# Transformer trunk with masked attention, gated retention and squared-ReLU feed-forward layers

A Trainium2 kernel in raw Bass, and a series of changes to it. Each change is traced through the code, then its result is given.

The trunk runs `DEPTH` layers, each with a norm, value projections, a loop over `PAIRS` for attention and retention, gates, an output projection, a second norm and a feed-forward loop over `CH`. The sync queue loads fp32 weight units into two `raw` slots, the scalar engine copies each to `w_hi`, GPSIMD writes the remainder to `w_lo`, and PE sums three products per tile in PSUM. The vector and scalar engines empty the PSUM banks and do the softmax, rotary, retention and norm arithmetic between matmuls, with GPSIMD taking the rotary cosine products. Counting semaphores, several with a starting credit, order every hand-over between engines and every reuse of a slot or bank. At the end PE transposes `x` into `sc` and `pt`, the scalar engine copies each block to one half of `stage`, and the sync queue stores it.

## The inputs

The reference program's inputs, by name, type and shape:

~~~text
x: float32 [1, 512, 1024]
mix_norm: float32 [2, 1024]
w_in: float32 [2, 1024, 9728]
w_a: float32 [2, 512, 1024]
w_b: float32 [2, 1024, 1024]
w_o: float32 [2, 1024, 1024]
ffn_norm: float32 [2, 1024]
w_up: float32 [2, 1024, 4096]
w_down: float32 [2, 4096, 1024]
final_norm: float32 [1024]
~~~

## The kernel

This version passes the check below. Parts that the changes do not touch are left out, as marked.

~~~python
from contextlib import ExitStack
import concourse.bass as bass
from concourse import mybir
P = 128
F32 = mybir.dt.float32
F32R = mybir.dt.float32r
BF16 = mybir.dt.bfloat16
ALU = mybir.AluOpType
ACT = mybir.ActivationFunctionType
EPS = 1e-6
SHUFFLE = [(i + 8 if i < 8 else i - 8) if i < 16 else i for i in range(32)]
UNIT_CREDIT = 2
MM_CREDIT = 4
BANK_CREDIT = 1
def trunk(nc, a):
    S = a["x"].shape[1]
    D = a["x"].shape[2]
    DEPTH = a["w_in"].shape[0]
    KT = D // P
    TB = S // P
    FF = a["w_up"].shape[2]
    GROUPS, PAIRS = 3, 4
    DH = 64
    A_W = GROUPS * PAIRS * P
    RH, RV = 4, 256
    AW = PAIRS * P
    KA = AW // P
    CH = FF // D
    COL_QR = 3 * A_W
    COL_VR = COL_QR + 2 * RH * P
    COL_GR = COL_VR + RH * RV
    COL_GA = COL_GR + RH * RV
    COL_GB = COL_GA + D
    V_U, P_U, G_U, O_U, M_U = 2, 6, 4, 2, 8
# ... lines 35 to 39 left out
    LU = M0 + CH * M_U
    LQ = LU - P0
    with ExitStack() as ctx:
        def sb(name, shape, dt):
            return ctx.enter_context(nc.sbuf_tensor(name, shape, dt))
        def ps(name, cols):
            return ctx.enter_context(nc.psum_tensor(name, [P, cols], F32))
        def sem(name):
            return ctx.enter_context(nc.semaphore(name))
# ... lines 49 to 60 left out
        ones_r = sb("ones_r", [P, P], F32)
        gains = sb("gains", [P, 2 * DEPTH + 1, KT], F32)
        gain = sb("gain", [P, 2, KT], F32)
        eps = sb("eps", [P, 1], F32)
# ... lines 65 to 67 left out
        def at(scope, name, shape, dt):
            off = top.get(scope, zone0)
            n = 2 if dt == BF16 else 4
            for d in shape[1:]:
                n *= d
            top[scope] = off + -(-n // 32) * 32
            return nc.alloc_sbuf_tensor_at(name, shape, dt, offset=off)
        z = at("P", "z", [P, KT, S], F32)
        yA = at("P", "yA", [P, KA, S], F32)
        vA = at("P", "vA", [P, TB, A_W], F32)
        qk = at("P", "qk", [P, 2 * GROUPS, S], F32)
        qkR = at("P", "qkR", [P, 2, S], F32)
        vR = at("P", "vR", [P, TB, RV], F32)
        ST = at("P", "ST", [P, sum(range(1, TB + 1)) * P], F32)
# ... lines 82 to 100 left out
        u_hi, u_lo = z_hi, z_lo
        top["N"] = pad
        ssum = at("N", "ssum", [P, S], F32)
        sq = at("N", "sq", [P, 2, S], F32)
        std = at("N", "std", [P, S], F32)
        hn = at("N", "hn", [P, 2, S], F32)
        relu = at("N", "relu", [P, 2, S], F32)
        relu2 = at("N", "relu2", [P, 2, S], F32)
        x_nat = at("X", "x_nat", [P, TB, D], F32)
        mask_in = at("X", "mask_in", [P, TB, S + 2 * P], F32)
        stage = at("Y", "stage", [P, 2, D], F32)
        for k_, v_ in top.items():
            assert v_ <= nc.sbuf_usable_end, (k_, v_, nc.sbuf_usable_end)
        pj = [ps(f"pj{i}", S) for i in range(2)]
        sc = ps("sc", 2 * S)
        pt = ps("pt", 2 * S)
        yo = ps("yo", S)
        rb = ps("rb", S)
        vbank = [sc[:, 0:S], sc[:, S:2 * S], pt[:, 0:S], pt[:, S:2 * S]]
        const_in = sem("const_in")
        const_set = sem("const_set")
        mask_set = sem("mask_set")
        x_in = sem("x_in")
        x_turned = sem("x_turned")
        x_init = sem("x_init")
        gain_set = sem("gain_set")
        landed = [sem(f"landed{i}") for i in range(2)]
        hi_done = sem("hi_done")
        lo_done = sem("lo_done")
        mm_done = sem("mm_done")
        bank_free = [sem(f"bank_free{i}") for i in range(2)]
# ... lines 132 to 139 left out
        v_done = sem("v_done")
        v_out = sem("v_out")
        rot_swap = sem("rot_swap")
        rot_sin = sem("rot_sin")
# ... lines 144 to 151 left out
        att_rden = sem("att_rden")
        att_y = sem("att_y")
        y_turned = sem("y_turned")
        y_out = sem("y_out")
        decay_in = sem("decay_in")
        st_mm = sem("st_mm")
        st_out = sem("st_out")
        ret_mm = sem("ret_mm")
        ret_sq = sem("ret_sq")
        ret_out = sem("ret_out")
        ret_sum = sem("ret_sum")
        ret_mean = sem("ret_mean")
# ... lines 164 to 172 left out
        merged = sem("merged")
        m_hi_done = sem("m_hi_done")
        m_ready = sem("m_ready")
        relu2_done = sem("relu2_done")
        u_hi_done = sem("u_hi_done")
        u_ready = sem("u_ready")
        f_done = sem("f_done")
        f_turned = sem("f_turned")
        f_staged = sem("f_staged")
        out_done = [sem(f"out_done{i}") for i in range(2)]
        st0 = [sum(S - P * i for i in range(j)) for j in range(TB)]
        def by_residue(v):
            return v.rearrange("p (m r) -> p r m", r=4)
        block = ctx.enter_context(nc.Block())
        w_in_t = a["w_in"].rearrange("l (k p) (t c) -> l p k t c", p=P, c=P)
        w_in_u = a["w_in"].rearrange("l (k p) (t c) -> l p k t c", p=P, c=2 * P)
        w_in_v = a["w_in"].rearrange("l (k p) (t c) -> l p k t c", p=P, c=4 * P)
        w_a_u = a["w_a"].rearrange("l (k p) (t c) -> l p k t c", p=P, c=2 * P)
        w_b_u = a["w_b"].rearrange("l (k p) (t c) -> l p k t c", p=P, c=2 * P)
        w_o_u = a["w_o"].rearrange("l (k p) (t c) -> l p k t c", p=P, c=2 * P)
        w_up_u = a["w_up"].rearrange("l (k p) (t c) -> l p k t c", p=P, c=2 * P)
        w_down_u = a["w_down"].rearrange("l (f k p) (t c) -> l p f k t c", p=P, k=KT, c=2 * P)
        @block.sync
        def _(sp):
            sp.dma_start(x_nat[:], a["x"].rearrange("b (t p) d -> p (b t) d", p=P)).then_inc(x_in, 16)
            for dst, name in ((ident, "ident"), (cosA, "cosA"), (sinA, "sinA"), (cosR, "cosR"), (sinR, "sinR"),
                              (mask_in, "mask"), (gains, "gains")):
                sp.dma_start(dst[:], a[name]).then_inc(const_in, 16)
            def load(n, s, halves):
                sp.wait_ge(lo_done, n - 2 + 1 + UNIT_CREDIT)
                for dst, src in halves:
                    sp.dma_start(dst, src).then_inc(landed[s], 16)
            def tiles(s, v, t0, t1):
                d = raw[s][:].rearrange("p (k o c) -> p k o c", o=2, c=P)
                return [(d[:, :, 0, :], v[:, :, t0, :]), (d[:, :, 1, :], v[:, :, t1, :])]
            def cols(s, v, t, kt=KT):
                d = raw[s][:].rearrange("p (k c) -> p k c", k=KT)
                m = kt // 2
                return [(d[:, 0:m, :], v[:, 0:m, t, :]), (d[:, m:kt, :], v[:, m:kt, t, :])]
            with sp.Fori(0, DEPTH) as l:
                with sp.Fori(0, GROUPS) as g:
                    for u in range(V_U):
                        d = raw[u][:].rearrange("p (k c) -> p k c", k=4)
                        load(l * LU + V0 + g * V_U + u, u,
                             [(d[:, m:m + 2, :], w_in_v[l, :, 4 * u + m:4 * u + m + 2, 2 * GROUPS + g, :])
                              for m in (0, 2)])
                with sp.Fori(0, PAIRS) as i:
                    n = l * LU + P0 + i * P_U
                    for g in range(GROUPS):
                        load(n + g, g % 2, tiles(g % 2, w_in_t[l], PAIRS * g + i, PAIRS * (GROUPS + g) + i))
                    load(n + 3, 1, tiles(1, w_in_t[l], COL_QR // P + i, COL_QR // P + RH + i))
                    load(n + 4, 0, cols(0, w_in_u[l], COL_VR // 256 + i))
                    sp.wait_ge(st_out, (l * PAIRS + i) * TB + 1)
                    sp.dma_start(decay[:], a["decay"][i]).then_inc(decay_in, 16)
                    load(n + 5, 1, cols(1, w_in_u[l], COL_GR // 256 + i))
                with sp.Fori(0, 4) as p:
                    n = l * LU + G0 + p * G_U
                    load(n + 0, 0, cols(0, w_in_u[l], COL_GA // 256 + p))
                    load(n + 1, 1, cols(1, w_in_u[l], COL_GB // 256 + p))
                    load(n + 2, 0, cols(0, w_b_u[l], p))
                    load(n + 3, 1, cols(1, w_a_u[l], p, KA))
                with sp.Fori(0, 2) as i:
                    for u in range(O_U):
                        load(l * LU + O0 + i * O_U + u, u, cols(u, w_o_u[l], 2 * i + u))
                with sp.Fori(0, CH) as c:
                    n = l * LU + M0 + c * M_U
                    for u in range(4):
                        load(n + u, u % 2, cols(u % 2, w_up_u[l], 4 * c + u))
                    for u in range(4):
                        load(n + 4 + u, u % 2, cols(u % 2, w_down_u[l, :, c], u))
            sp.wait_ge(lo_done, DEPTH * LU - 1 + UNIT_CREDIT)
            sp.sem_inc(landed[0], 32)
            out_v = a["out"].rearrange("b (t p) d -> (b t) p d", p=P)
            for b in range(TB):
                sp.wait_ge(f_staged, b + 1)
                sp.dma_start(out_v[b], stage[:, b % 2, :]).then_inc(out_done[b % 2], 16)
            for s in out_done:
                sp.wait_ge(s, 16 * TB // 2)
        @block.scalar
        def _(act):
            act.wait_ge(const_set, 3)
            def split_unit(half, n, s):
                act.wait_ge(landed[s], half * 32 + 32)
                act.wait_ge(mm_done, n * 2 - 2 + MM_CREDIT)
                nc.scalar.copy(w_hi[s][:], raw[s][:]).then_inc(hi_done, 1)
            def ahead(l, base, per, i, u):
                k = u + 1
                split_unit(l * (LU // 2) + base // 2 + i * (per // 2) + k // 2, l * LU + base + i * per + k, k % 2)
            def banks(l, base, per, i, u):
                return l * LQ + base - P0 + i * per + u
            def norm(J, after):
                act.wait_ge(x_init, KT)
                for o in range(2):
                    act.wait_ge(bank_free[o], after + BANK_CREDIT)
                for k in range(KT):
                    if k >= 2:
                        act.wait_ge(sum_done, J * (KT - 1) + max(k - 2, 1))
                    nc.scalar.activation(sq[:, k % 2, :], x[:, k, :], ACT.Square).then_inc(sq_done, 1)
                act.wait_ge(mean_done, J + 1)
                nc.scalar.activation(std[:], rb[:], ACT.Sqrt, bias=eps[:]).then_inc(std_done, 1)
            def norm_hi(J):
                for k in range(KT):
                    act.wait_ge(hn_done, J * KT + k + 1)
                    nc.scalar.copy(h_hi[:, k, :], hn[:, k % 2, :]).then_inc(h_hi_done, 1)
            act.wait_ge(landed[0], 32)
            nc.scalar.copy(w_hi[0][:], raw[0][:]).then_inc(hi_done, 1)
            with act.Fori(0, DEPTH) as l:
                norm(2 * l, l * LQ)
                norm_hi(2 * l)
                with act.Fori(0, GROUPS) as g:
                    for u in range(V_U):
                        ahead(l, V0, V_U, g, u)
                with act.Fori(0, PAIRS) as i:
                    J = l * PAIRS + i
                    n = l * LU + P0 + i * P_U
                    q = banks(l, P0, P_U, i, 0)
                    def tile(u, o):
                        act.wait_ge(mm_done, (n + u) * 2 + o + 1 + MM_CREDIT)
                    def rot_in(u, o):
                        t = 2 * u + o
                        tile(u, o)
                        act.wait_ge(rot_out, J * 8 + t + 1)
                        if u < GROUPS:
                            nc.scalar.copy(rot[0][:], pj[o][:]).then_inc(bank_free[o], 1)
                        else:
                            nc.scalar.copy(rot[0][:], pj[o][:])
                            nc.scalar.copy(swp[0:64, :], pj[o][64:128, :])
                            nc.scalar.copy(swp[64:128, :], pj[o][0:64, :]).then_inc(bank_free[o], 1)
                    def exp(b):
                        act.wait_ge(att_masked, J * 8 + b + 1)
                        nc.scalar.activation(prob[0][:], prob[0][:], ACT.Exp, scale=-1.0,
                                             bias=nmax[:, b % 2:b % 2 + 1],
                                             accum_out=den[:, b:b + 1]).then_inc(att_exp, 1)
                    def probT_out(b):
                        act.wait_ge(att_turned, J * 8 + b + 1)
                        if b >= 1:
                            act.wait_ge(att_pv, J * 8 + b)
                        nc.scalar.copy(probT[:], pt[:, 0:S + 2 * P]).then_inc(att_probT, 1)
                    for u in range(GROUPS):
                        ahead(l, P0, P_U, i, u)
                        rot_in(u, 0)
# ... lines 314 to 327 left out
                    def vR_out(o):
                        tile(4, o)
                        if o == 0:
                            act.wait_ge(ret_mm, J * 2 + 1 + 1)
                        nc.scalar.copy(vR[:, 2 * o:2 * o + 2, :].rearrange("p b c -> p (b c)"),
                                       pj[o][:]).then_inc(bank_free[o], 1)
                    vR_out(0)
                    probT_out(4)
                    exp(5)
                    probT_out(5)
                    exp(6)
                    ahead(l, P0, P_U, i, 5)
                    vR_out(1)
                    probT_out(6)
                    exp(7)
                    probT_out(7)
                    def ret_square(e):
                        act.wait_ge(ret_out, J * 2 + e + 1)
                        nc.scalar.activation(sqR[e], rb[:],
                                             ACT.Square).then_inc(ret_sq, 1)
                    def gate_exp(o):
                        tile(5, o)
                        nc.scalar.activation(silu[:, o, :], pj[o][:], ACT.Exp, scale=-1.0).then_inc(sig_exp, 1)
                    sqR = [probT[:, 0:S], rot[0][:]]
                    act.wait_ge(att_pv, J * 8 + 8)
                    ret_square(0)
                    gate_exp(0)
# ... lines 355 to 365 left out
                with act.Fori(0, 4) as p:
                    J = l * 4 + p
# ... lines 368 to 380 left out
                with act.Fori(0, CH) as c:
                    J = l * CH + c
# ... lines 383 to 388 left out
                            nc.scalar.activation(relu[:, o, :], pj[o][:], ACT.Relu).then_inc(bank_free[o], 1)
                            act.wait_ge(relu2_done, J * 8 + t + 1)
                            nc.scalar.copy(u_hi[:, t, :], relu2[:, o, :]).then_inc(u_hi_done, 1)
                    for u in range(4, 8):
                        ahead(l, M0, M_U, c, u)
            norm(2 * DEPTH, DEPTH * LQ)
            for b in range(TB):
                act.wait_ge(f_turned, b + 1)
                if b >= 2:
                    act.wait_ge(out_done[b % 2], 16 * (b // 2))
                nc.scalar.copy(stage[:, b % 2, :], (sc, pt)[b % 2][:]).then_inc(f_staged, 1)
        @block.gpsimd
        def _(pool):
            nc.gpsimd.memset(ones_d[:], 1.0 / D).then_inc(const_set, 1)
            nc.gpsimd.memset(ones_r[:], 1.0 / RV).then_inc(const_set, 1)
            nc.gpsimd.memset(eps[:], EPS).then_inc(const_set, 1)
            pool.sem_inc(lo_done, UNIT_CREDIT)
            def lo(n, s):
                pool.wait_ge(hi_done, n + 1)
                nc.gpsimd.tensor_tensor(w_lo[s][:], raw[s][:], w_hi[s][:], ALU.subtract).then_inc(lo_done, 1)
            lo(0, 0)
            pool.wait_ge(const_in, 16 * 7)
            with pool.Fori(0, DEPTH) as l:
                with pool.Fori(0, GROUPS) as g:
                    for u in range(V_U):
                        lo(l * LU + V0 + g * V_U + u + 1, (u + 1) % 2)
                with pool.Fori(0, PAIRS) as i:
                    J = l * PAIRS + i
                    n = l * LU + P0 + i * P_U
                    q = l * LQ + i * P_U
                    for u in range(P_U):
                        lo(n + u + 1, (u + 1) % 2)
                        for o in range(2 if u < 4 else 0):
                            pool.wait_ge(bank_free[o], q + u + 1 + BANK_CREDIT)
                            pool.wait_ge(rot_out, J * 8 + 2 * u + o + 1)
                            nc.gpsimd.tensor_tensor(rcos[:], rot[0][:], (cosA if u < 3 else cosR)[:],
                                                    ALU.mult).then_inc(rot_cos, 1)
                with pool.Fori(0, (LU - G0) // 2) as j:
                    for u in range(2):
                        lo(l * LU + G0 + 2 * j + u + 1, (u + 1) % 2)
        @block.vector
        def _(dve):
            for s in bank_free:
                dve.sem_inc(s, BANK_CREDIT)
            dve.sem_inc(rot_out, 1)
            dve.sem_inc(y_out, 1)
            dve.sem_inc(ret_std, 1)
            dve.sem_inc(st_out, 1)
            dve.sem_inc(v_out, TB)
            dve.sem_inc(m_ready, 2)
            dve.wait_ge(const_in, 16 * 7)
            nc.vector.tensor_copy(mask[:], mask_in[:]).then_inc(mask_set, 1)
            for k in range(KT):
                dve.wait_ge(x_turned, k + 1)
                nc.vector.tensor_copy(x[:, k, :], pj[k % 2][:]).then_inc(x_init, 1)
            def norm(J):
                for k in range(1, KT):
                    dve.wait_ge(sq_done, J * KT + k + 1)
                    if k > 1:
                        dve.wait_ge(sum_done, J * (KT - 1) + k - 1)
                    nc.vector.tensor_tensor(ssum[:], sq[:, 0, :] if k == 1 else ssum[:], sq[:, k % 2, :],
                                            ALU.add).then_inc(sum_done, 1)
                dve.wait_ge(std_done, J + 1)
                nc.vector.reciprocal(std[:], std[:]).then_inc(rstd_done, 1)
                dve.wait_ge(rstd_done, J + 1)
            def norm_h(J, which):
                def scaled(k):
                    if k >= 2:
                        dve.wait_ge(h_ready, J * KT + k - 1)
                    nc.vector.scalar_tensor_tensor(out=hn[:, k % 2, :], in0=x[:, k, :],
                                                   scalar=gain[:, which, k:k + 1], in1=std[:],
                                                   op0=ALU.mult, op1=ALU.mult).then_inc(hn_done, 1)
# ... lines 461 to 467 left out
            with dve.Fori(0, DEPTH) as l:
                nc.vector.tensor_scalar(gain[:].rearrange("p w k -> p (w k)"),
                                        gains[:, bass.ds(l * 2, 2), :].rearrange("p w k -> p (w k)"), 1.0, None,
                                        ALU.mult).then_inc(gain_set, 1)
                norm(2 * l)
                dve.wait_ge(gain_set, l + 1)
                norm_h(2 * l, 0)
                with dve.Fori(0, GROUPS) as g:
                    J = l * GROUPS + g
                    for b in range(TB):
                        if b < TB - 1:
                            dve.wait_ge(v_done, J * (TB - 1) + b + 1)
                        else:
                            dve.wait_ge(mm_done, (l * LU + V0 + g * V_U + 2) * 2 + MM_CREDIT)
                        nc.vector.tensor_scalar(vA[:, b, bass.ds(g * 512, 512)], vbank[b], 1.0, None,
                                                ALU.mult).then_inc(v_out, 1)
                with dve.Fori(0, PAIRS) as i:
                    J = l * PAIRS + i
                    n = l * LU + P0 + i * P_U
                    q = l * LQ + i * P_U
                    def rotary(u, o):
                        t = 2 * u + o
                        dve.wait_ge(bank_free[o], q + u + 1 + BANK_CREDIT)
                        if u < GROUPS:
                            nc.vector.memset(tick[:], 0.0)
                            nc.vector.stream_shuffle(swp[:], rot[0][:], SHUFFLE).then_inc(rot_swap, 1)
                            dve.wait_ge(rot_swap, J * 6 + t + 1)
                        nc.vector.tensor_tensor(swp[:], swp[:], (sinA if u < GROUPS else sinR)[:],
                                                ALU.mult).then_inc(rot_sin, 1)
                        dve.wait_ge(rot_sin, J * 8 + t + 1)
                        dve.wait_ge(rot_cos, J * 8 + t + 1)
                        if u < GROUPS:
                            nc.vector.tensor_tensor(qk[:, t, :].rearrange("p (r m) -> p r m", r=4),
                                                    by_residue(rcos[:]), by_residue(swp[:]),
                                                    ALU.add).then_inc(rot_out, 1)
                        else:
                            nc.vector.tensor_tensor(qkR[:, o, :], rcos[:], swp[:], ALU.add).then_inc(rot_out, 1)
                    def masked(b):
                        if b == 0:
                            dve.wait_ge(mask_set, 1)
                        dve.wait_ge(att_qk, J * 8 + b + 1)
                        if b >= 1:
                            dve.wait_ge(att_turned, J * 8 + b)
                        nc.vector.memset(tick[:], 0.0)
                        nc.vector.tensor_tensor_reduce(
                            out=prob[0][:], in0=sc[:, 0:S + 2 * P], in1=mask[:, b // 2, :],
                            scale=-(DH ** -0.5), scalar=3e38, op0=ALU.add, op1=ALU.min,
                            accum_out=nmax[:, b % 2:b % 2 + 1]).then_inc(att_masked, 1)
                    def y_block(b):
                        dve.wait_ge(att_exp, J * 8 + b + 1)
                        nc.vector.reciprocal(rden[:, b:b + 1], den[:, b:b + 1]).then_inc(att_rden, 1)
                        dve.wait_ge(att_pv, J * 8 + b + 1)
                        dve.wait_ge(att_rden, J * 8 + b + 1)
                        c = (b % 2) * DH
                        nc.vector.tensor_scalar(ysb[:, b // 2, c:c + DH],
                                                yo[:, (b // 2) * P + c:(b // 2) * P + c + DH],
                                                rden[:, b:b + 1], None, ALU.mult).then_inc(att_y, 1)
                    def st_decayed(j):
                        dve.wait_ge(st_mm, J * TB + j + 1)
                        w = S - j * P
                        if j == 0:
                            dve.wait_ge(decay_in, J * 16 + 16)
                        nc.vector.tensor_tensor(ST[:, st0[j]:st0[j] + w], rb[:, 0:w], decay[:, 0:w],
                                                ALU.mult).then_inc(st_out, 1)
                    def ret_copy(e):
                        dve.wait_ge(ret_mm, J * 2 + e + 1 + 2)
                        nc.vector.tensor_scalar(z[:, bass.ds(2 * i + e, 1), :].rearrange("p k s -> p (k s)"),
                                                rb[:], 1.0, None, ALU.mult).then_inc(ret_out, 1)
                    def silu_gate(o):
                        dve.wait_ge(sig_exp, J * 2 + o + 1)
                        nc.vector.tensor_scalar(silu[:, o, :], silu[:, o, :], 1.0, None, ALU.add).then_inc(sig_add, 1)
                        dve.wait_ge(sig_add, J * 2 + o + 1)
                        nc.vector.reciprocal(silu[:, o, :], silu[:, o, :]).then_inc(sig_rec, 1)
                        dve.wait_ge(sig_rec, J * 2 + o + 1)
                        nc.vector.tensor_tensor(silu[:, o, :], pj[o][:], silu[:, o, :],
                                                ALU.mult).then_inc(bank_free[o], 1)
# ... lines 544 to 586 left out
                with dve.Fori(0, 4) as p:
                    J = l * 4 + p
# ... lines 589 to 614 left out
                with dve.Fori(0, CH) as c:
                    J = l * CH + c
# ... lines 617 to 639 left out
        def _(pe):
# ... lines 641 to 645 left out
            for k in range(KT):
                if k >= 2:
                    pe.wait_ge(x_init, k - 1)
                for b in range(TB):
                    last = nc.tensor.transpose(pj[k % 2][:, b * P:(b + 1) * P], x_nat[:, b, k * P:(k + 1) * P],
                                               ident[:])
                last.then_inc(x_turned, 1)
            pe.wait_ge(x_init, KT)
            def mean(J):
                pe.wait_ge(sum_done, (J + 1) * (KT - 1))
                nc.tensor.matmul(rb[:], ones_d[:], ssum[:], start=True, stop=True).then_inc(mean_done, 1)
            def weights(n):
                pe.wait_ge(lo_done, n + 1 + UNIT_CREDIT)
            def three(out, s, wc, acts, first, last):
                nc.tensor.matmul(out, w_hi[s][:, wc], acts[0], start=first, stop=False)
                nc.tensor.matmul(out, w_hi[s][:, wc], acts[1], start=False, stop=False)
                return nc.tensor.matmul(out, w_lo[s][:, wc], acts[0], start=False, stop=last)
            def tile_half(s, o, acts, ks, kt=KT, ready=None):
                for k in ks:
                    if ready:
                        ready(k)
                    mm = three(pj[o][:], s, slice(k * 256 + o * P, k * 256 + o * P + P),
                               (acts[0][:, k, :], acts[1][:, k, :]), k == 0, k == kt - 1)
                if ks[-1] == kt - 1:
                    mm.then_inc(mm_done, 1)
            def unit(n, q, s, acts, kt=KT, ready=None):
                weights(n)
                for o in range(2):
                    pe.wait_ge(bank_free[o], q + BANK_CREDIT)
                    tile_half(s, o, acts, range(kt), kt, ready if o == 0 else None)
            h = (h_hi, h_lo)
            with pe.Fori(0, DEPTH) as l:
                mean(2 * l)
                with pe.Fori(0, GROUPS) as g:
                    J = l * GROUPS + g
                    for u in range(V_U):
                        weights(l * LU + V0 + g * V_U + u)
                        for kk in range(4):
# ... lines 684 to 686 left out
                            for b in range(TB):
                                if k == 0:
                                    pe.wait_ge(v_out, J * TB + b + 1)
                                hh, hl = by_residue(h_hi[:, k, :])[:, b], by_residue(h_lo[:, k, :])[:, b]
                                nc.tensor.matmul(vbank[b], hh, w_hi[u][:, w], start=(k == 0), stop=False)
                                nc.tensor.matmul(vbank[b], hh, w_lo[u][:, w], start=False, stop=False)
                                mm = nc.tensor.matmul(vbank[b], hl, w_hi[u][:, w], start=False, stop=(k == KT - 1))
                                if k == KT - 1 and b < TB - 1:
                                    mm.then_inc(v_done, 1)
                        mm.then_inc(mm_done, 2)
                with pe.Fori(0, PAIRS) as i:
                    J = l * PAIRS + i
                    n = l * LU + P0 + i * P_U
                    q = l * LQ + i * P_U
                    off = [[pe.snap(i * P + (g * AW + hh * DH)) for hh in range(2)] for g in range(GROUPS)]
                    def scores(b):
                        r, rows = b // 2, slice((b % 2) * DH, (b % 2) * DH + DH)
                        if b == 0:
                            pe.wait_ge(rot_out, J * 8 + 6 + 1)
                            pe.wait_ge(v_out, l * GROUPS * TB + (GROUPS + 1) * TB)
                        else:
                            pe.wait_ge(att_masked, J * 8 + b)
                        Q = slice(r * P, r * P + P)
                        nc.tensor.matmul(sc[:, 0:S], qk[rows, 0, Q], qk[rows, 1, :], start=True, stop=True)
                        nc.tensor.matmul(sc[:, S:S + P], qk[rows, 2, Q], qk[rows, 3, Q], start=True, stop=True)
                        nc.tensor.matmul(sc[:, S + P:S + 2 * P], qk[rows, 4, Q], qk[rows, 5, Q],
                                         start=True, stop=True).then_inc(att_qk, 1)
                    def turn(b):
                        pe.wait_ge(att_exp, J * 8 + b + 1)
                        if b >= 1:
                            pe.wait_ge(att_probT, J * 8 + b)
                        for j in range(TB + 2):
                            mm = nc.tensor.transpose(pt[:, j * P:(j + 1) * P], prob[0][:, j * P:(j + 1) * P], ident[:])
                        mm.then_inc(att_turned, 1)
                    def values(b):
                        r, hh = b // 2, b % 2
                        out = yo[:, r * P + hh * DH:r * P + hh * DH + DH]
                        if b == 0:
                            pe.wait_ge(y_out, J + 1)
                        else:
                            pe.wait_ge(att_y, J * 8 + b)
                        pe.wait_ge(att_probT, J * 8 + b + 1)
                        for j in range(TB + 2):
                            blk, g = (j, 0) if j < TB else (r, j - TB + 1)
                            mm = nc.tensor.matmul(out, probT[:, j * P:(j + 1) * P],
                                                  vA[:, blk, bass.ds(off[g][hh], DH)],
                                                  start=(j == 0), stop=(j == TB + 1))
                        mm.then_inc(att_pv, 1)
                    def st(j):
                        if j == 0:
                            pe.wait_ge(rot_out, J * 8 + 8 + 1)
                            pe.wait_ge(ret_std, J + 1)
                        else:
                            pe.wait_ge(st_out, J * TB + j + 1)
                        nc.tensor.matmul(rb[:, 0:S - j * P], qkR[:, 1, j * P:(j + 1) * P], qkR[:, 0, j * P:S],
                                         start=True, stop=True).then_inc(st_mm, 1)
                    def ret(e):
                        if e == 0:
                            pe.wait_ge(st_out, J * TB + TB + 1)
                            for o in range(2):
                                pe.wait_ge(bank_free[o], q + 5 + BANK_CREDIT)
                        else:
                            pe.wait_ge(ret_out, J * 2 + 1)
                            pe.wait_ge(ret_sq, J * 2 + 1)
                        for j in range(TB):
                            w = S - j * P
                            mm = nc.tensor.matmul(rb[:, j * P:S], vR[:, j, e * P:(e + 1) * P],
                                                  ST[:, st0[j]:st0[j] + w], start=(j == 0), stop=(j == TB - 1))
                        mm.then_inc(ret_mm, 1)
                    for u in range(GROUPS):
                        unit(n + u, q + u, u % 2, h)
                    for s in range(12):
# ... lines 759 to 764 left out
                        if u != 4:
                            tile_half(sl, o, h, range(4 * half, 4 * half + 4))
                        else:
                            b = 2 * o + half
                            out = pj[o][:, half * RV:(half + 1) * RV]
# ... lines 770 to 785 left out
                        if 9 <= s < 11:
                            ret(s - 9)
                    pe.wait_ge(att_y, J * 8 + 8)
                    for r in range(TB):
                        mm = nc.tensor.transpose(yo[:, r * P:(r + 1) * P], ysb[:, r, :], ident[:])
                    mm.then_inc(y_turned, 1)
                    pe.wait_ge(ret_sum, J + 1)
                    pe.wait_ge(ret_out, J * 2 + 2)
                    nc.tensor.matmul(rb[:], ones_r[:], rcos[:], start=True, stop=True).then_inc(ret_mean, 1)
                with pe.Fori(0, 4) as p:
# ... lines 796 to 802 left out
                with pe.Fori(0, 2) as i:
                    for u in range(O_U):
                        unit(l * LU + O0 + i * O_U + u, l * LQ + O0 - P0 + i * O_U + u, u, (m_hi, m_lo), KT,
                             (lambda k: pe.wait_ge(m_ready, l * KT + k + 1 + 2)) if u == 0 else None)
                mean(2 * l + 1)
                with pe.Fori(0, CH) as c:
                    n = l * LU + M0 + c * M_U
                    q = l * LQ + M0 - P0 + c * M_U
                    for u in range(4):
                        unit(n + u, q + u, u % 2, h, KT,
                             (lambda k: pe.wait_ge(h_ready, l * 2 * KT + KT + k + 1)) if u == 0 else None)
                    for u in range(4):
                        unit(n + 4 + u, q + 4 + u, u % 2, (u_hi, u_lo), KT,
                             (lambda k: pe.wait_ge(u_ready, (l * CH + c) * 8 + k + 1)) if u == 0 else None)
            mean(2 * DEPTH)
            for b in range(TB):
                if b == 0:
                    pe.wait_ge(f_done, KT)
                if b >= 2:
                    pe.wait_ge(f_staged, b - 1)
                for k in range(KT):
                    mm = nc.tensor.transpose((sc, pt)[b % 2][:, k * P:(k + 1) * P], x[:, k, b * P:(b + 1) * P], ident[:])
                mm.then_inc(f_turned, 1)
def constants(S, D):
    import numpy as np
    f = np.float32
    pos = np.arange(S, dtype=f)
    def tables(half, base):
        inv = (f(1.0) / (f(base) ** (np.arange(half, dtype=f) / f(half)))).astype(f)
        ang = (pos[None, :] * inv[:, None]).astype(f)
        return np.cos(ang).astype(f), np.sin(ang).astype(f)
    cosA, sinA = np.ones((P, S), f), np.zeros((P, S), f)
    c, s = tables(8, 500000.0)
    for h in (0, 64):
        cosA[h:h + 8], cosA[h + 8:h + 16] = c, c
        sinA[h:h + 8], sinA[h + 8:h + 16] = -s, s
    c, s = tables(64, 10000.0)
    cosR, sinR = np.concatenate([c, c]), np.concatenate([-s, s])
    lg = np.log1p(-(f(2.0) ** (f(-5.0) - np.arange(4, dtype=f)))).astype(f)
    diff = (np.arange(S)[None, :] - np.arange(P)[:, None]).astype(f)
    decay = np.exp(np.maximum(diff, f(0))[:, None, :] * lg[None, :, None])
    decay = (np.where(diff[:, None, :] >= 0, decay, f(0)) * f(P ** -0.5)).astype(f)
    token = np.array([4 * m + r for r in range(4) for m in range(S // 4)])
    mask = np.empty((P, 4, S + 2 * P), f)
    for r in range(4):
        tq = token[r * P:(r + 1) * P]
        d1 = tq[:, None] - token[None, :]
        d2 = tq[:, None] - tq[None, :]
        mask[:, r, 0:S] = np.where((d1 >= 0) & (d1 <= 128), 0, -1e30)
        mask[:, r, S:S + P] = np.where(d2 >= 0, 0, -1e30)
        mask[:, r, S + P:] = np.where((d2 >= 0) & (d2 % 16 == 0), 0, -1e30)
    return {"cosA": cosA, "sinA": sinA, "cosR": cosR.astype(f), "sinR": sinR.astype(f), "decay": np.ascontiguousarray(decay.transpose(1, 0, 2)),
            "mask": mask, "ident": np.eye(P, dtype=f)}
_INS = ["x", "w_in", "w_a", "w_b", "w_o", "w_up", "w_down"]
def kernel(**inputs):
    import numpy as np
    import concourse.bacc as bacc
    from concourse.bass_utils import run_bass_kernel_spmd
    nc = bacc.Bacc("TRN2", target_bir_lowering=False, num_devices=1)
    arrays = {n: np.ascontiguousarray(inputs[n]) for n in _INS}
    shape = arrays["x"].shape
    norms = [g for pair in zip(inputs["mix_norm"], inputs["ffn_norm"]) for g in pair] + [inputs["final_norm"]]
    gains = np.stack([np.asarray(g) for g in norms]).reshape(len(norms), -1, P)
    arrays["gains"] = np.ascontiguousarray(gains.transpose(2, 0, 1))
    arrays.update(constants(shape[1], shape[2]))
    feeds, aps = {}, {}
    for name, v in arrays.items():
        feeds[f"in_{name}"] = v
        aps[name] = nc.dram_tensor(f"in_{name}", v.shape, mybir.dt.from_np(v.dtype), kind="ExternalInput").ap()
    aps["out"] = nc.dram_tensor("out_x", shape, F32, kind="ExternalOutput").ap()
    trunk(nc, aps)
    r = run_bass_kernel_spmd(nc, [feeds], core_ids=[0])
    return r.results[0]["out_x"]
~~~

## The check

Each version is built for the chip and then run in the instruction-level simulator with its race detector on. The run must end, and the outputs must be finite and agree with the reference within bounds. A version can fail by a data race (a PSUM bank conflict among them), a semaphore race, a deadlock, NaN or inf, wrong values, a read of memory that it has not written, or a refusal by the build. The simulator fills memory that was never written with NaN and refuses most reads of bytes that still belong to an earlier tile.

## Change 1, to the kernel above

~~~diff
--- before.py
+++ after.py
@@ -107,7 +107,6 @@
         relu = at("N", "relu", [P, 2, S], F32)
         relu2 = at("N", "relu2", [P, 2, S], F32)
         x_nat = at("X", "x_nat", [P, TB, D], F32)
-        mask_in = at("X", "mask_in", [P, TB, S + 2 * P], F32)
         stage = at("Y", "stage", [P, 2, D], F32)
         for k_, v_ in top.items():
             assert v_ <= nc.sbuf_usable_end, (k_, v_, nc.sbuf_usable_end)
@@ -119,7 +118,6 @@
         vbank = [sc[:, 0:S], sc[:, S:2 * S], pt[:, 0:S], pt[:, S:2 * S]]
         const_in = sem("const_in")
         const_set = sem("const_set")
-        mask_set = sem("mask_set")
         x_in = sem("x_in")
         x_turned = sem("x_turned")
         x_init = sem("x_init")
@@ -179,7 +177,7 @@
         f_done = sem("f_done")
         f_turned = sem("f_turned")
         f_staged = sem("f_staged")
-        out_done = [sem(f"out_done{i}") for i in range(2)]
+        out_done = sem("out_done")
         st0 = [sum(S - P * i for i in range(j)) for j in range(TB)]
         def by_residue(v):
             return v.rearrange("p (m r) -> p r m", r=4)
@@ -196,7 +194,7 @@
         def _(sp):
             sp.dma_start(x_nat[:], a["x"].rearrange("b (t p) d -> p (b t) d", p=P)).then_inc(x_in, 16)
             for dst, name in ((ident, "ident"), (cosA, "cosA"), (sinA, "sinA"), (cosR, "cosR"), (sinR, "sinR"),
-                              (mask_in, "mask"), (gains, "gains")):
+                              (mask, "mask"), (gains, "gains")):
                 sp.dma_start(dst[:], a[name]).then_inc(const_in, 16)
             def load(n, s, halves):
                 sp.wait_ge(lo_done, n - 2 + 1 + UNIT_CREDIT)
@@ -245,9 +243,8 @@
             out_v = a["out"].rearrange("b (t p) d -> (b t) p d", p=P)
             for b in range(TB):
                 sp.wait_ge(f_staged, b + 1)
-                sp.dma_start(out_v[b], stage[:, b % 2, :]).then_inc(out_done[b % 2], 16)
-            for s in out_done:
-                sp.wait_ge(s, 16 * TB // 2)
+                sp.dma_start(out_v[b], stage[:, b % 2, :]).then_inc(out_done, 16)
+            sp.wait_ge(out_done, 16 * TB)
         @block.scalar
         def _(act):
             act.wait_ge(const_set, 3)
@@ -395,7 +392,7 @@
             for b in range(TB):
                 act.wait_ge(f_turned, b + 1)
                 if b >= 2:
-                    act.wait_ge(out_done[b % 2], 16 * (b // 2))
+                    act.wait_ge(out_done, 16 * (b - 1))
                 nc.scalar.copy(stage[:, b % 2, :], (sc, pt)[b % 2][:]).then_inc(f_staged, 1)
         @block.gpsimd
         def _(pool):
@@ -437,7 +434,6 @@
             dve.sem_inc(v_out, TB)
             dve.sem_inc(m_ready, 2)
             dve.wait_ge(const_in, 16 * 7)
-            nc.vector.tensor_copy(mask[:], mask_in[:]).then_inc(mask_set, 1)
             for k in range(KT):
                 dve.wait_ge(x_turned, k + 1)
                 nc.vector.tensor_copy(x[:, k, :], pj[k % 2][:]).then_inc(x_init, 1)
@@ -503,8 +499,6 @@
                         else:
                             nc.vector.tensor_tensor(qkR[:, o, :], rcos[:], swp[:], ALU.add).then_inc(rot_out, 1)
                     def masked(b):
-                        if b == 0:
-                            dve.wait_ge(mask_set, 1)
                         dve.wait_ge(att_qk, J * 8 + b + 1)
                         if b >= 1:
                             dve.wait_ge(att_turned, J * 8 + b)
@@ -824,6 +818,7 @@
                     mm = nc.tensor.transpose((sc, pt)[b % 2][:, k * P:(k + 1) * P], x[:, k, b * P:(b + 1) * P], ident[:])
                 mm.then_inc(f_turned, 1)
 def constants(S, D):
+    import ml_dtypes
     import numpy as np
     f = np.float32
     pos = np.arange(S, dtype=f)
@@ -852,7 +847,7 @@
         mask[:, r, S:S + P] = np.where(d2 >= 0, 0, -1e30)
         mask[:, r, S + P:] = np.where((d2 >= 0) & (d2 % 16 == 0), 0, -1e30)
     return {"cosA": cosA, "sinA": sinA, "cosR": cosR.astype(f), "sinR": sinR.astype(f), "decay": np.ascontiguousarray(decay.transpose(1, 0, 2)),
-            "mask": mask, "ident": np.eye(P, dtype=f)}
+            "mask": mask.astype(ml_dtypes.bfloat16), "ident": np.eye(P, dtype=f)}
 _INS = ["x", "w_in", "w_a", "w_b", "w_o", "w_up", "w_down"]
 def kernel(**inputs):
     import numpy as np
~~~

The bfloat16 mask is loaded straight into `mask`, without `mask_in`, the vector copy or `mask_set`, and the two `out_done` semaphores become one. Two things are to be checked: whether `masked` reads `mask` only after its load, ordered by the `const_in` wait alone, and whether `out_done` at `16 * (b - 1)` proves that the store from `stage[:, b % 2, :]` has finished.

The sync queue starts seven constant loads, `mask` among them, and each adds 16 to `const_in`. The vector stream waits for `16 * 7` = 112 ahead of its compute. That is the sum of all seven loads, so no part of them can reach it. `masked` comes later in the same stream, so `mask` is complete at its first read.

For the output, `TB` is 4 and `stage` has two halves. The scalar engine fills both, for `b` = 0 and 1, with no `out_done` wait. `f_staged` reaches 2, so the sync queue has store 0 and store 1 in flight, each adding 16 to the one `out_done`. At `b` = 2 the scalar engine waits for `16 * (b - 1)` = 16 and overwrites `stage[:, 0, :]`, the source of store 0.

The Trainium skill's page "DMA: Bandwidth & Descriptors" states that up to 16 engines post a transfer's increments separately. Increments of store 1 can make up the 16 while store 0 still reads its half, so this wait is a semaphore race.

Verdict: it fails with a semaphore race.

Result: the version failed with a semaphore race.

~~~text
SemaphoreRace: Activation (I-1400) waits for semaphore $163 out_done >= 16, which can be met by SP (I-566) (incremented it to 16) and also by SP (I-568) (incremented it to 32): on hardware the wait may pass after either.
~~~

## Change 2, to the kernel above

~~~diff
--- before.py
+++ after.py
@@ -107,7 +107,6 @@
         relu = at("N", "relu", [P, 2, S], F32)
         relu2 = at("N", "relu2", [P, 2, S], F32)
         x_nat = at("X", "x_nat", [P, TB, D], F32)
-        mask_in = at("X", "mask_in", [P, TB, S + 2 * P], F32)
         stage = at("Y", "stage", [P, 2, D], F32)
         for k_, v_ in top.items():
             assert v_ <= nc.sbuf_usable_end, (k_, v_, nc.sbuf_usable_end)
@@ -119,7 +118,6 @@
         vbank = [sc[:, 0:S], sc[:, S:2 * S], pt[:, 0:S], pt[:, S:2 * S]]
         const_in = sem("const_in")
         const_set = sem("const_set")
-        mask_set = sem("mask_set")
         x_in = sem("x_in")
         x_turned = sem("x_turned")
         x_init = sem("x_init")
@@ -179,7 +177,7 @@
         f_done = sem("f_done")
         f_turned = sem("f_turned")
         f_staged = sem("f_staged")
-        out_done = [sem(f"out_done{i}") for i in range(2)]
+        out_done = sem("out_done")
         st0 = [sum(S - P * i for i in range(j)) for j in range(TB)]
         def by_residue(v):
             return v.rearrange("p (m r) -> p r m", r=4)
@@ -196,7 +194,7 @@
         def _(sp):
             sp.dma_start(x_nat[:], a["x"].rearrange("b (t p) d -> p (b t) d", p=P)).then_inc(x_in, 16)
             for dst, name in ((ident, "ident"), (cosA, "cosA"), (sinA, "sinA"), (cosR, "cosR"), (sinR, "sinR"),
-                              (mask_in, "mask"), (gains, "gains")):
+                              (mask, "mask"), (gains, "gains")):
                 sp.dma_start(dst[:], a[name]).then_inc(const_in, 16)
             def load(n, s, halves):
                 sp.wait_ge(lo_done, n - 2 + 1 + UNIT_CREDIT)
@@ -245,9 +243,8 @@
             out_v = a["out"].rearrange("b (t p) d -> (b t) p d", p=P)
             for b in range(TB):
                 sp.wait_ge(f_staged, b + 1)
-                sp.dma_start(out_v[b], stage[:, b % 2, :]).then_inc(out_done[b % 2], 16)
-            for s in out_done:
-                sp.wait_ge(s, 16 * TB // 2)
+                sp.dma_start(out_v[b], stage[:, b % 2, :]).then_inc(out_done, 16)
+            sp.wait_ge(out_done, 16 * TB)
         @block.scalar
         def _(act):
             act.wait_ge(const_set, 3)
@@ -342,7 +339,7 @@
                     exp(7)
                     probT_out(7)
                     def ret_square(e):
-                        act.wait_ge(ret_out, J * 2 + e + 1)
+                        act.wait_ge(ret_mm, J * 2 + e + 1 + 2)
                         nc.scalar.activation(sqR[e], rb[:],
                                              ACT.Square).then_inc(ret_sq, 1)
                     def gate_exp(o):
@@ -395,7 +392,7 @@
             for b in range(TB):
                 act.wait_ge(f_turned, b + 1)
                 if b >= 2:
-                    act.wait_ge(out_done[b % 2], 16 * (b // 2))
+                    act.wait_ge(out_done, 16 * (b - 1))
                 nc.scalar.copy(stage[:, b % 2, :], (sc, pt)[b % 2][:]).then_inc(f_staged, 1)
         @block.gpsimd
         def _(pool):
@@ -437,7 +434,6 @@
             dve.sem_inc(v_out, TB)
             dve.sem_inc(m_ready, 2)
             dve.wait_ge(const_in, 16 * 7)
-            nc.vector.tensor_copy(mask[:], mask_in[:]).then_inc(mask_set, 1)
             for k in range(KT):
                 dve.wait_ge(x_turned, k + 1)
                 nc.vector.tensor_copy(x[:, k, :], pj[k % 2][:]).then_inc(x_init, 1)
@@ -503,8 +499,6 @@
                         else:
                             nc.vector.tensor_tensor(qkR[:, o, :], rcos[:], swp[:], ALU.add).then_inc(rot_out, 1)
                     def masked(b):
-                        if b == 0:
-                            dve.wait_ge(mask_set, 1)
                         dve.wait_ge(att_qk, J * 8 + b + 1)
                         if b >= 1:
                             dve.wait_ge(att_turned, J * 8 + b)
@@ -824,6 +818,7 @@
                     mm = nc.tensor.transpose((sc, pt)[b % 2][:, k * P:(k + 1) * P], x[:, k, b * P:(b + 1) * P], ident[:])
                 mm.then_inc(f_turned, 1)
 def constants(S, D):
+    import ml_dtypes
     import numpy as np
     f = np.float32
     pos = np.arange(S, dtype=f)
@@ -852,7 +847,7 @@
         mask[:, r, S:S + P] = np.where(d2 >= 0, 0, -1e30)
         mask[:, r, S + P:] = np.where((d2 >= 0) & (d2 % 16 == 0), 0, -1e30)
     return {"cosA": cosA, "sinA": sinA, "cosR": cosR.astype(f), "sinR": sinR.astype(f), "decay": np.ascontiguousarray(decay.transpose(1, 0, 2)),
-            "mask": mask, "ident": np.eye(P, dtype=f)}
+            "mask": mask.astype(ml_dtypes.bfloat16), "ident": np.eye(P, dtype=f)}
 _INS = ["x", "w_in", "w_a", "w_b", "w_o", "w_up", "w_down"]
 def kernel(**inputs):
     import numpy as np
~~~

The mask is loaded directly as bfloat16, one `out_done` replaces two, and `ret_square` waits on `ret_mm` instead of `ret_out`. Two things are to be checked: whether `ret_square` and `ret_copy` may access `rb` with no order between them, and whether `out_done` at `16 * (b - 1)` identifies the finished store whose half of `stage` is about to be overwritten.

`ret(e)` on PE writes `rb` and ends with `mm.then_inc(ret_mm, 1)`. `ret_copy(e)` on the vector engine waits for `ret_mm` at `J * 2 + e + 1 + 2` and reads `rb[:]`. `ret_square(e)` on the scalar engine now waits for the same value, 3 for `J` = 0 and `e` = 0, and reads `rb[:]` too. The deleted wait named `ret_out`, which `ret_copy` raises when its read is done. `att_pv`, awaited before `ret_square(0)`, is raised by `values` on PE.

One PE increment thus releases both readers. `rb` is 512 fp32 columns, 2048 bytes, one bank on 128 partitions. The Trainium skill's page "PSUM — Partial Sum Buffer" states that two engines on one bank and quadrant collide, reads against reads included. The two reads of `rb` are a data race.

`out_done` is a second fault: stores 0 and 1 are in flight together and both feed the 16 awaited at `b` = 2. That wait stands after the layer loop, so `rb` is met first.

Verdict: it fails with a data race.

Result: the version failed with a data race.

~~~text
PsumBankConflict: PSUM bank conflict (core 0): Activation READ(rb) and the earlier DVE READ(rb) both use PSUM bank 7, partitions 0-31, and nothing orders them: the earlier instruction is DVE instruction #116 and engine Activation is only synchronized with DVE instructions through #115. Two engines may not access one 2048-byte PSUM bank within the same 32-partition quadrant at the same time, reads included and whether or not their bytes overlap (here partitions 0-127 on DVE and 0-127 on Activation): the bank is one single-ported RAM per partition and the hardware does not arbitrate. On trn2 the NEFF runs to completion and NRT reports TRAINIUM_NC_ERROR_TYPE_PSUM_COLLISION (NRT_EXEC_COMPLETED_WITH_ERR, code 1004), a colliding read can return corrupted data and a colliding Activation or DVE write is mostly dropped; measured for every pairing of a PE write, an Activation read or write and a DVE read or write in one block, clean across quadrants and across banks. Order the two with a semaphore wait, or put them on different banks. (neuron-cc's scheduler fences such pairs, in a pass concourse does not run; Tile serializes the accesses to each PSUM bank.)
[cut]
~~~

## Change 3, to the kernel above

~~~diff
--- before.py
+++ after.py
@@ -503,8 +503,6 @@
                         else:
                             nc.vector.tensor_tensor(qkR[:, o, :], rcos[:], swp[:], ALU.add).then_inc(rot_out, 1)
                     def masked(b):
-                        if b == 0:
-                            dve.wait_ge(mask_set, 1)
                         dve.wait_ge(att_qk, J * 8 + b + 1)
                         if b >= 1:
                             dve.wait_ge(att_turned, J * 8 + b)
~~~

The wait on `mask_set` is removed from `masked`, while the vector copy from `mask_in` into `mask` still increments that semaphore. Two things are to be checked: whether the first `att_qk` increment can be reached only through vector increments issued after that copy, and whether the remaining waits order the copy's write of `mask` before the first read in `masked`.

`scores(b)` with `b` >= 1 waits on `att_masked`, which `masked` raises, so the first `att_qk` increment is that of `scores(0)`. For `l` = 0 it waits for `v_out` at `(GROUPS + 1) * TB` = 16. `dve.sem_inc(v_out, TB)` supplies 4, and the other 12 are the `tensor_scalar` writes of `vA`, 3 groups of 4 blocks. These are vector instructions placed after the copy into `mask`. `rot_out` at 7 needs 6 rotary additions beyond its starting 1, on the same engine. `att_qk` at 1 therefore lies behind vector work issued after the copy.

The copy and `masked` share one engine, whose queue is strict FIFO. The Trainium skill's page "VectorE: DVE Perf Modes" states that the stale same-engine read is removed by a semaphore or by one intervening vector op. Here the `KT` copies into `x`, the norm and the 12 `vA` writes intervene, and `att_qk` rests on completions among them. The copy runs once, before the layer loop, so every later `masked` follows it too.

Verdict: it passes the check.

Result: the version passed the check.
